# A change to a kernel

A Trainium2 kernel in raw Bass. Each change is traced through the code before it is run; then its result is given, and at the end why.

## The inputs

From the reference program:

~~~python
D_MODEL = 1024
BATCH = 1
SEQ = 1024
DEPTH = 1
D_MIX = D_MODEL
POOL_WIDTH = D_MIX // 4
POOL_WINDOWS = (2, 4, 8, 16)
N_POOL_GROUPS = len(POOL_WINDOWS)
POOL_GROUP_DIM = POOL_WIDTH // N_POOL_GROUPS
SSD_WIDTH = D_MIX - POOL_WIDTH
SSD_HEAD_DIM = 64
SSD_HEADS = SSD_WIDTH // SSD_HEAD_DIM
SSD_GROUPS = 4
SSD_HEADS_PER_GROUP = SSD_HEADS // SSD_GROUPS
SSD_STATE = 128
SSD_CONV = 4
SSD_CHUNK = 128
SSD_CONV_DIM = SSD_WIDTH + 2 * SSD_GROUPS * SSD_STATE
IN_PROJ_DIM = POOL_WIDTH + SSD_WIDTH + SSD_CONV_DIM + SSD_HEADS
N_EXPERT_GROUPS = 4
EXPERTS_PER_GROUP = 8
N_EXPERTS = N_EXPERT_GROUPS * EXPERTS_PER_GROUP
TOP_K = 2
EXPERT_FF = 512
MOE_BLOCK = 128
NORM_EPS = 1e-6
N_MIXERS = 4
HEAD_DIM = 64
N_Q_HEADS = D_MODEL // HEAD_DIM
N_KV_HEADS = 4
GQA_GROUP = N_Q_HEADS // N_KV_HEADS
ATTN_Q_DIM = N_Q_HEADS * HEAD_DIM
ATTN_KV_DIM = N_KV_HEADS * HEAD_DIM
ATTN_IN_DIM = ATTN_Q_DIM + 2 * ATTN_KV_DIM
SWA_WINDOW = 128
SWA_BLOCK = 128
MOBA_BLOCK = 256
def setup_inputs(seed=0):
    out = dict(first_inputs(seed))
    for name, value in second_inputs(seed + 1).items():
        if name != "x":
            out[name + "_2"] = value
    return out
def setup_inputs(seed=0):
    import zlib
    import numpy as np
    out = dict(_drawn_inputs(seed))
    spreads = {}
    factors = {'b_group': 6.06,
     'b_router': 4.984,
     'norm_mix_2': 5.799,
     'norm_ffn_2': 4.076,
     'swa_sinks_2': 31.464}
    for name, (base, spread) in spreads.items():
        noise = np.random.default_rng([zlib.crc32(name.encode()), seed]).standard_normal(out[name].shape)
        drawn = base * np.exp(spread * noise) if base else spread * noise
        out[name] = __import__('jax').numpy.asarray(drawn.astype(out[name].dtype))
    for name, factor in factors.items():
        out[name] = (out[name] * factor).astype(out[name].dtype)
    return out
~~~

## The kernel

This version passes the check below. Parts that the changes do not touch are left out, as marked.

~~~python
from contextlib import ExitStack, contextmanager
import concourse.bass as bass
from concourse import mybir
import numpy as np
ALU = mybir.AluOpType
ACT = mybir.ActivationFunctionType
AX = mybir.AxisListType
F32 = mybir.dt.float32
F32R = mybir.dt.float32r
I32 = mybir.dt.int32
P = 128
T = 1024
D = 1024
KT = D // P
NT = T // P
HALF = 512
POOL_T, SSD_T, CONV_T = 2, 6, 14
CONV = 4
HEADS, HD, GROUPS, STATE = 12, 64, 4, 128
HPG = HEADS // GROUPS
CH = 128
NCH = T // CH
EG, EPG = 4, 8
NE = EG * EPG
# ... lines 25 to 30 stand in the diff
NPAIR, RING = UT // 2, 17
FW, YW = FF // CT, D // CT
Q_HEADS, KV_HEADS = 16, 4
FFT = 2816 // P
# ... lines 35 to 44 left out
for _n, _w in (("b_ada", 48), ("conv_w", CONV_T * CONV), ("conv_b", CONV_T), ("d_skip", SSD_T),
               ("pool_scale", POOL_T), ("ssd_norm_w", SSD_T), ("final_norm_w", KT), ("norm_mix", KT),
               ("norm_ffn", KT), ("final_norm", KT), ("router_b", EG + NE), ("sinks", Q_HEADS),
               ("dt_bias", 1), ("a_log", 1)):
    COLS[_n] = slice(_at, _at + _w)
    _at += _w
NCOLS = _at
# ... lines 52 to 58 stand in the diff
class Lane:
    def __init__(self, stage, key):
        self.stage, self.key = stage, key
        self.sem = stage.sem("n_" + key)
# ... lines 63 to 69 left out
    def __call__(self, ins, name=None):
        ins.then_inc(self.sem, 1)
        self.count += 1
        if name:
            self.stage.marks[self.stage.name, self.key, name] = (self.count, self.per, self.trips if self.i is not None else 0)
# ... lines 75 to 78 left out
    def loop(self, trips):
        key = (self.stage.name, self.key, "loop", self.loops)
# ... lines 81 to 91 left out
class Stage:
# ... lines 93 to 103 left out
    def sb(self, name, shape, dt=F32):
        return self.ctx.enter_context(self.nc.sbuf_tensor(f"{self.name}_{name}", shape, dt))
    def ps(self, name, shape, dt=F32):
        return self.ctx.enter_context(self.nc.psum_tensor(f"{self.name}_{name}", shape, dt))
# ... lines 108 to 112 left out
    def wait(self, eng, lane, name, i=None):
        count, per, trips = self.counts.get((self.name, lane.key, name), (CREDIT + 1, 0, 0))
        if trips and i is None:
            i = trips - 1
        eng.wait_ge(lane.sem, count + per * i if trips and per else count)
# ... lines 118 to 128 left out
    def wait(self, e, name, step):
        e.wait_ge(self.sem[name], step + (self.lead + 1))
class Gemm:
    def __init__(self, st, kt=KT, psum=True):
        self.st = st
# ... lines 134 to 143 left out
    def load(self, sp, i, base, b, src, kt=KT):
        sp.wait_ge(self.s_split, 2 * i + (base + b + 1))
        sp.dma_start(self.raw[:, b, 0:kt * P], src).then_inc(self.s_loaded[b], 16)
    def split(self, pool, i, base, b, kt=KT):
# ... lines 148 to 153 left out
        pool.tensor_tensor(lo, raw, hi.bitcast(F32), ALU.subtract).then_inc(self.s_split, 1)
    def first(self, sp=None, by=None, srcs=()):
        for b in range(2):
            if sp:
                sp.dma_start(self.raw[:, b, :], srcs[b]).then_inc(self.s_loaded[b], 16)
            if by:
# ... lines 160 to 165 left out
                by.tensor_tensor(self.lo[:, b, :], self.raw[:, b, :], self.hi[:, b, :].bitcast(F32), ALU.subtract).then_inc(self.s_split, 1)
# ... lines 167 to 169 left out
    def mult(self, pe, i, base, b, xh, xl, kt=KT, hs=(0, HALF), before=None, to=None):
# ... lines 171 to 189 left out
class Kernel:
    def __init__(self, nc, ins, out, counts, marks):
        self.nc, self.ins, self.out, self.counts, self.marks = nc, ins, out, counts, marks
    def warm(self, e, bank, n):
        for _ in range(n):
            m = e.matmul(bank[:, 0:3 * P], self.const("ident"), self.consts[:, 0:3 * P], start=True, stop=True)
        return m
# ... lines 197 to 201 left out
    def build(self, upto=None):
        nc = self.nc
        with ExitStack() as ctx:
            sb = lambda n, s, d=F32: ctx.enter_context(nc.sbuf_tensor(n, s, d))
            self.cols = sb("cols", [P, NCOLS])
            self.consts = sb("consts", [P, NEARLY])
# ... lines 208 to 221 left out
            with self.stage("moew") as self.weights:
                self.raw = self.weights.sb("raw", [P, RING, 2 * D])
                self.xg, self.idx = self.weights.sb("xg", [P, D]), self.weights.sb("idx", [P, 1], I32)
                self.s_w = [self.weights.sem(f"w{p}") for p in range(UT // 2)]
# ... lines 226 to 236 left out
    def const(self, name, rows=P):
        at = CONSTS[name]
        if at.start >= NEARLY:
            return self.late[0:rows, at.start - NEARLY:at.stop - NEARLY]
        return self.consts[0:rows, at]
    def rstd(self, st, sq_sum, total, rstd, name="rstd", after=None):
        def pe(e):
            after(e)
            for h in range(0, T, HALF):
                m = e.matmul(total[:, h:h + HALF], self.const("ones"), sq_sum[:, h:h + HALF], start=True, stop=True)
            st.pe(m, name + "_sum")
# ... lines 248 to 290 left out
    def sum_squares(self, st, sq, acc, ready, each=lambda e, k: None):
# ... lines 292 to 307 left out
    def modulation(self, st, wa, silu_c, s_wa, first, trips, per=3):
        s_ada = st.sem("ada")
        def load(e, i):
            for k in range(per):
                e.wait_ge(s_ada, per * i + (k + 1))
                e.dma_start(wa[k], self.ins["w_ada"][per * i + (first + k)]).then_inc(s_wa[k], 16)
        def dve(e, i):
            for k in range(per):
                e.wait_ge(s_wa[k], 16 * i + 16)
                e.scalar_tensor_tensor(wa[k], wa[k], 1.0, silu_c[:, :], ALU.mult, ALU.mult,
                                       accum_out=self.mod[:, bass.ds(per * i + (first + k), 1)]).then_inc(s_ada, 1)
# ... lines 319 to 327 left out
    def mixer_in(self):
# ... lines 329 to 331 left out
        PAD, NB, WA = 16, 4, 5
# ... lines 333 to 336 left out
        order = [t for k in range(KT) for t in (KT + k, k)] + [2 * KT, 2 * KT + 1, 46, 47]
        with self.stage("in") as st:
# ... lines 339 to 360 left out
            turned = {("raw", t): (turn, mixes)[(t + t // NB) % 2] for t in range(NT)}
            spread = {q: (turn, mixes)[q] for q in range(2)}
# ... lines 363 to 367 left out
            with st.block() as blk:
                @blk.sync
                def _(e):
                    def tokens(t):
                        e.dma_start(xtok[:, t, :], ins["x"][t]).then_inc(s_x[t], 16)
                    def ada(n):
                        if n >= WA:
                            e.wait_ge(s_first_ada, n - WA + 1)
                        e.dma_start(first_wa[:, n % WA, :], ins["w_ada"][order[n]]).then_inc(s_first_wa[n % WA], 16)
# ... lines 377 to 381 left out
                    e.dma_start(self.consts[:, :], ins["consts"][:, 0:NEARLY]).then_inc(s_cols, 16)
# ... lines 383 to 424 left out
                def _(e):
# ... lines 426 to 469 left out
                    ident = self.consts[0:HEADS, 0:HEADS]
                    for src, at in ((0, 0), (1, HALF)):
                        st.wait(e, st.dve, "dt" if src == 0 else "dta")
# ... lines 473 to 499 left out
                def _(e):
# ... lines 501 to 517 left out
                    def spread_out(q):
                        st.wait(e, st.pe, f"spread{q}")
# ... lines 520 to 598 left out
                def _(e):
# ... lines 600 to 604 left out
                    ones = slice(KT, 2 * KT)
# ... lines 606 to 609 left out
                    def ada(n):
                        e.wait_ge(s_first_wa[n % WA], 16 * (n // WA) + 16)
                        e.scalar_tensor_tensor(first_wa[:, n % WA, :], first_wa[:, n % WA, :], 1.0, silu_c, ALU.mult, ALU.mult,
                                               accum_out=self.mod[:, order[n]:order[n] + 1]).then_inc(s_first_ada, 1)
# ... lines 614 to 621 left out
                        st.dve(e.tensor_tensor(diag[q].rearrange("p (t n) -> p t n", n=P), self.const("ident").unsqueeze(1).to_broadcast([P, NB, P]),
                                               root[:, NB * q:NB * q + NB].unsqueeze(2).to_broadcast([P, NB, P]), ALU.mult), f"diag{q}")
# ... lines 624 to 627 left out
                    def scaled(n):
                        h, k = FIRST[n]
                        st.wait(e, st.act, f"spread{h}")
# ... lines 631 to 676 left out
                    e.wait_ge(s_first_ada, len(order))
# ... lines 678 to 715 left out
                    for src, dst in ((0, self.dt_tok), (1, dta_tok)):
                        st.wait(e, st.pe, f"dt_turned{src}")
# ... lines 718 to 720 left out
                    for j in range(POOL_T):
# ... lines 722 to 734 left out
                        for half, src in ((0, s), (1, r)):
                            rows = slice(64 * half, 64 * half + 64)
# ... lines 737 to 748 left out
    def ssd(self):
# ... lines 750 to 753 left out
        with self.stage("ssd") as st:
# ... lines 755 to 765 left out
            cb, bt, idle = (st.ps(n, [P, HALF]) for n in ("cb", "bt", "idle"))
            s_fill, s_zeros, s_state0, s_skip = (st.sem(n) for n in ("fill", "zeros", "state0", "skip"))
            s_row = [st.sem(f"row{b}") for b in range(3)]
            spread = lambda e, c: e.wait_ge(s_row[c % 3], 16 * (c // 3) + 16)
# ... lines 770 to 783 left out
            with st.block() as blk:
                @blk.sync
                def _(e):
                    for c in range(NCH):
# ... lines 788 to 795 left out
                        if c == 3:
                            e.wait_ge(s_zeros, 1)
                            with e.Fori(2 * T // P, NGRP) as i:
                                e.dma_start(self.y_dram[bass.ds(i * P, P), :].rearrange("p (a d) -> p a d", a=2), zeros.unsqueeze(1).to_broadcast([P, 2, HALF])).then_inc(s_fill, 16)
# ... lines 800 to 802 left out
                    e.wait_ge(s_fill, 16 * (NGRP - 2 * T // P))
                @blk.gpsimd
                def _(e):
                    steps.start(e, "pool")
                    d_skip = self.cols[:, COLS["d_skip"]]
                    e.tensor_tensor(skip[:, :, :], self.const("ident").unsqueeze(1).to_broadcast([P, SSD_T, P]),
                                    d_skip.unsqueeze(2).to_broadcast([P, SSD_T, P]), ALU.mult).then_inc(s_skip, 1)
# ... lines 810 to 815 left out
                def _(e):
# ... lines 817 to 822 left out
                    def turn_b(c):
                        wait(e, "btok", c - 1)
                        for g in range(GROUPS):
                            k = e.transpose(bt[:, g * P:(g + 1) * P], xbc[:, B0 + g, cols(c)], self.const("ident"))
# ... lines 827 to 844 left out
                                    k = e.matmul(xy[HD * j:HD * (j + 1), at], w[:, (h + j) * HD:(h + j + 1) * HD], x[:, (h + j) * CH:(h + j + 1) * CH],
                                                 start=False, stop=last)
                        done(k, "y")
# ... lines 848 to 854 stand in the diff
                        if c + 1 < NCH:
                            decays(c + 1)
                        outputs(c)
# ... lines 858 to 868 left out
                def _(e):
                    steps.start(e, "act")
                    e.preload_act_table(ACT.Exp)
                    def exps(c):
                        b, row = c % 2, ce[c % 3]
                        spread(e, c)
# ... lines 875 to 951 left out
    def mixer_out(self):
# ... lines 953 to 955 left out
        with self.stage("mixout") as st:
# ... lines 957 to 970 left out
            with st.block() as blk:
# ... lines 972 to 989 left out
                        st.pool(e.tensor_scalar(wide[:, k, :], self.const("ones"), shift[:, k:k + 1], None, ALU.mult), "wide")
# ... lines 991 to 995 left out
                def _(e):
# ... lines 997 to 1005 left out
                    def spread(j):
                        if j:
                            st.wait(e, st.dve, f"normed1{j - 1}")
                        for q in range(2):
                            for h in range(2):
                                rows = slice(64 * h + 32 * q, 64 * h + 32 * q + 32)
# ... lines 1012 to 1072 left out
                def _(e):
# ... lines 1074 to 1076 left out
                    def split(b):
                        e.wait_ge(g.s_first, b + 1)
                        e.tensor_tensor(g.lo[:, b, :], self.w_first[:, b, :], g.hi[:, b, :].bitcast(F32), ALU.subtract).then_inc(g.s_split, 1)
# ... lines 1080 to 1088 left out
                    for n, (h, j) in enumerate(steps):
                        st.wait(e, st.pe, f"spread{j}")
# ... lines 1091 to 1107 left out
                    st.dve(e.tensor_copy(self.lg, logits[:, 0:NT * R]))
        self.keep.close()
    def tables(self, sb):
# ... lines 1111 to 1117 stand in the diff
        self.lg = self.w_route[:, :, :].rearrange("p k r -> p (k r)")
    def route(self):
        ins, nc, x = self.ins, self.nc, self.x
        R, NB = EG + NE, NGRP + 2
        with self.stage("route") as st:
            htok = lambda t: self.raw[:, 2 * NPAIR + t // 2, t % 2 * D:(t % 2 + 1) * D]
            root = st.sb("root", [P, NT])
# ... lines 1125 to 1131 stand in the diff
                n = int(np.prod(shape))
                if name not in W:
                    W[name] = st.sb(name, [P, n])
                a = W[name][:, 0:n]
                if len(shape) == 2:
                    return a.rearrange("p (a b) -> p a b", b=shape[1])
                if len(shape) == 3:
                    return a.rearrange("p (a b c) -> p a b c", b=shape[1], c=shape[2])
                return a
# ... lines 1141 to 1146 stand in the diff
                def _(e):
                    e.dma_start(self.late[:, :], ins["consts"][:, NEARLY:NCONST]).then_inc(s_late, 16)
                    for n in range(2 * NPAIR):
                        o, p = n // NPAIR, n % NPAIR
                        if o:
                            e.wait_ge(self.s_w[p], 16 * o)
                        e.dma_start(self.raw[:, n, :].rearrange("p (a d) -> p a d", a=2), self.expert_pair(o, p)).then_inc(self.s_w[p], 16)
                    e.wait_ge(s_h, 16 * NT)
                    for n in range(2 * NPAIR, RING):
                        o, p = n // NPAIR, n % NPAIR
                        e.wait_ge(self.s_w[p], 16 * o)
                        e.dma_start(self.raw[:, n, :].rearrange("p (a d) -> p a d", a=2), self.expert_pair(o, p)).then_inc(self.s_w[p], 16)
                    e.wait_ge(self.s_spill, 16 * KT)
                @blk.tensor
                def _(e):
                    st.pe.start(e)
                    for t in range(NT):
                        m = e.matmul(small[:, t:t + 1], self.acc_sq[:, t * P:(t + 1) * P], self.const("ones")[:, 0:1], start=True, stop=True)
                    st.pe(m, "sums")
                    def turn(t):
                        if t >= 2:
                            st.wait(e, st.act, f"htok{t - 2}")
                        for k in range(KT):
                            m = e.transpose(turned[t % 2][:, k * P:(k + 1) * P], x[:, k, t * P:(t + 1) * P], self.const("ident"))
                        st.pe(m, f"turned{t}")
                    for t in range(6):
                        turn(t)
                    st.wait(e, st.dve, "chosen")
                    e.matmul(ranks[:, 0:NT * NE], self.const("before"), both, start=True, stop=True)
                    m = e.matmul(ranks[:, NT * NE:2 * NT * NE], self.const("ones"), both, start=True, stop=True)
# ... lines 1177 to 1182 stand in the diff
                        m = e.matmul(small[:, NT:NT + NB], one_p[:, n, :], one_g[:, n, :], start=(n == 0), stop=(n == 2 * NT - 1))
                    st.pe(m, "rows")
                    st.wait(e, st.dve, "expert")
                    m = e.matmul(small[0:1, P:2 * P], expert, self.const("ident"), start=True, stop=True)
                    st.pe(m, "expert_row")
                @blk.scalar
                def _(e):
# ... lines 1190 to 1194 left out
                    for t in range(NT):
                        st.wait(e, st.pe, f"turned{t}")
                        st.act(e.activation(htok(t), turned[t % 2][:, :], ACT.Copy, scale=root[:, t:t + 1]), f"htok{t}")
# ... lines 1198 to 1204 left out
                def _(e):
                    st.wait(e, st.dve, "rows")
                    e.tensor_copy(self.idx[:, :], self.rows[:, 0:1]).then_inc(self.s_idx, 1)
# ... lines 1208 to 1210 left out
                    e.indirect_dma_start(out=self.xg[:, :], out_offset=None, in_=self.h_dram,
                                         in_offset=bass.IndirectOffsetOnAxis(ap=self.idx[:, 0:1], axis=0)).then_inc(self.s_g, 16)
                @blk.vector
                def _(e):
                    dve = st.dve
                    dve.start(e)
                    def do(ins, name=None):
                        dve(ins, name)
                        dve.settle()
                    def over(a, *shape):
                        return a.to_broadcast([P, *shape])
                    iota8 = self.const("iota8")
# ... lines 1223 to 1229 left out
                    PADS = NE // 2
                    run = [buf(f"run{b}", PADS + NE) for b in range(2)]
# ... lines 1232 to 1242 left out
                    do(e.tensor_tensor(g_exp, lg[:, :, 0:EG], over(g_most.unsqueeze(2), NT, EG), ALU.subtract), "g_arg")
                    el = lg[:, :, EG:].rearrange("p t (g x) -> p t g x", g=EG)
                    prod, within = buf("prod", NT, EG, EPG), buf("within", NT, EPG)
                    g_wide = over(g_one.unsqueeze(3), NT, EG, EPG)
                    do(e.tensor_tensor(prod, el, g_wide, ALU.mult))
                    do(e.tensor_reduce(within, prod.rearrange("p t g x -> p t x g"), AX.X, ALU.add))
                    one, most = [buf(f"one{k}", NT, EPG) for k in range(2)], [buf(f"most{k}", NT) for k in range(2)]
# ... lines 1250 to 1252 left out
                    do(e.tensor_tensor(e_exp, most[1], most[0], ALU.subtract), "e_arg")
                    hot = [buf(f"hot{k}", NT, EG, EPG) for k in range(2)]
                    for k in range(2):
                        do(e.tensor_tensor(hot[k], over(one[k].unsqueeze(2), NT, EG, EPG), g_wide, ALU.mult))
                    flat = [buf(f"hot{k}", NT * NE) for k in range(2)]
                    do(e.tensor_tensor(both, flat[0], flat[1], ALU.add), "chosen")
                    st.wait(e, st.pe, "ranked")
                    rank, tot = buf("rank", NT, NE), one_p[:, NT:NT + 2, :].rearrange("p a b -> p (a b)").rearrange("p (t x) -> p t x", x=NE)
                    upto, cnt = buf("prod", NT, NE), buf("cnt", NE)
                    do(e.tensor_copy(tot, ranks[:, NT * NE:2 * NT * NE].rearrange("p (t x) -> p t x", x=NE)))
                    do(e.memset(upto[:, 0, :], 0.0))
                    for t in range(1, NT):
# ... lines 1265 to 1282 stand in the diff
                        do(e.tensor_reduce(slot[:, k * NT:(k + 1) * NT], buf(f"hot{k}", NT, NE), AX.X, ALU.add))
                    in_block, blocks = buf("in_block", 2 * NT), buf("blocks", 2 * NT)
                    do(e.tensor_scalar(blocks, slot, 1.0 / P, -(P - 1) / (2.0 * P), ALU.mult, ALU.add))
                    do(e.tensor_scalar(blocks, blocks, ROUND, -ROUND, ALU.add, ALU.add))
                    do(e.scalar_tensor_tensor(in_block, blocks, -float(P), slot, ALU.mult, ALU.add))
                    do(e.tensor_tensor(one_g, over(blocks.unsqueeze(2), 2 * NT, NB), over(self.const("iota128")[:, 0:NB].unsqueeze(1), 2 * NT, NB), ALU.is_equal))
                    for k in range(2):
                        c = slice(k * NT, (k + 1) * NT)
                        do(e.tensor_tensor(one_g[:, c, :], one_g[:, c, :], over(self.const("tokid").unsqueeze(2), NT, NB), ALU.mult))
                        do(e.tensor_tensor(one_p[:, c, :], over(in_block[:, c].unsqueeze(2), NT, P), over(self.const("iota128").unsqueeze(1), NT, P), ALU.is_equal), f"one_p{k}")
                    ended = buf("ended", NE)
                    do(e.tensor_scalar(ended, end, self.const("tokid")[:, 0:1], None, ALU.is_le))
                    do(e.tensor_reduce(expert, ended, AX.X, ALU.add))
                    do(e.tensor_scalar(expert, expert, float(NE - 1), None, ALU.min), "expert")
                    do(e.tensor_copy(self.slots[:, :], slot))
                    do(e.tensor_copy(self.end_of[:, :], end))
                    begun, ng = buf("begun", NGRP), buf("ng", 1)
                    do(e.tensor_tensor(begun, over(end[:, NE - 1:NE], NGRP), self.const("group_steps"), ALU.is_gt))
                    do(e.tensor_reduce(ng, begun, AX.X, ALU.add))
# ... lines 1302 to 1304 left out
                    do(e.tensor_copy(self.rows[:, :], small[:, NT:NT + NB]), "rows")
                    do(e.tensor_copy(self.expert_of[0:1, :], small[0:1, P:P + NTAB]))
                    psum_, den = buf("g_sum", NT), buf("den", NT)
                    st.wait(e, st.act, "g_exp")
                    do(e.tensor_reduce(psum_, g_exp, AX.X, ALU.add))
                    st.wait(e, st.act, "e_exp")
                    do(e.tensor_scalar(den, e_exp, 1.0, None, ALU.add))
                    do(e.tensor_tensor(den, den, psum_, ALU.mult))
                    do(e.reciprocal(self.gates[:, 0:NT], den))
# ... lines 1314 to 1320 stand in the diff
        UP_ACT, LATE_ACT = ((2, 2),), ((), ((7, 1),))
        DOWN = {"dve": (8, 2), "act": (10, 2)}
        KC = FW // P
        with self.stage("moe") as st:
# ... lines 1325 to 1329 left out
            hu = [st.ps(f"hu{b}", [P, HALF]) for b in range(2)]
            yp = [st.ps(f"y{b}", [P, HALF]) for b in range(2)]
            xturn, aturn = st.ps("xturn", [P, D]), st.ps("aturn", [P, HALF])
            s_copied = [st.sem(f"copied{p}") for p in range(NPAIR)]
# ... lines 1334 to 1338 left out
            ngroups = lambda e: e.value_load(self.groups[0:1, 0:1], min_val=0, max_val=NGRP - 1)
            expert = lambda e, v: e.value_load(self.expert_of[0:1, bass.ds(v, 1)], min_val=0, max_val=NE - 1)
            place = lambda o, p: (NPAIR * o + p) % RING
            landed = lambda o, t, n: raw[:, bass.ds(place(o, t // 2), 1), D * (t % 2):D * (t % 2 + n)].rearrange("p a d -> p (a d)")
            flat = lambda w, t, n: w[:, t:t + n, :].rearrange("p t d -> p (t d)")
            rows = lambda j: slice(TOK * j, TOK * (j + 1))
            def copy_up(e, k, v, pieces, o, then=lambda: None):
                for n_, (t, n) in enumerate(pieces):
                    e.wait_ge(s_w[t // 2], 16 * o + 16)
                    e.wait_ge(s_upfree, KT * v + (t + n))
                    e.nop(nofuse=True)
                    to, src = flat(wup, t, n), landed(o, t, n)
# ... lines 1351 to 1354 left out
            def copy_down(e, k, v, o):
                t, n = DOWN[k]
                e.wait_ge(s_w[t // 2], 16 * o + 16)
                e.wait_ge(s_downfree, FF // P * v + (t - KT + n))
                e.nop(nofuse=True)
                to, src = flat(wdown, t - KT, n), landed(o, t, n)
                m = e.activation(to, src, ACT.Copy) if k == "act" else e.tensor_copy(to, src)
                m.then_inc(s_copied[t // 2], n)
            def copy_x(e, k, g):
# ... lines 1364 to 1366 left out
                for j in half:
                    to, src = xt[:, j, :], xturn[:, j * P:(j + 1) * P]
                    if k == "dve":
                        m = e.tensor_scalar(to, src, scale[:, j:j + 1], shift[:, j:j + 1], ALU.mult, ALU.add)
                    else:
                        m = e.activation(to, src, ACT.Identity, bias=shift[:, j:j + 1], scale=scale[:, j:j + 1])
                m.then_inc(s_xt[k], 1)
# ... lines 1374 to 1394 stand in the diff
                    e.wait_ge(s_upfree, KT * CT * n + KT * (CT + 1))
                    e.dma_start(self.x[:, :, :], self.xt_dram).then_inc(self.s_spill, 16)
                @blk.gpsimd
                def _(e):
                    n = ngroups(e)
                    def gather(g):
                        e.nop(nofuse=True)
                        e.tensor_copy(idx[:, :], self.rows[:, g:g + 1] if isinstance(g, int) else self.rows[:, bass.ds(g, 1)]).then_inc(s_idx, 1)
                        e.wait_ge(s_idx, g + 1)
                        e.nop(nofuse=True)
                        e.indirect_dma_start(out=xg[:, :], out_offset=None, in_=self.h_dram,
                                             in_offset=bass.IndirectOffsetOnAxis(ap=idx[:, 0:1], axis=0)).then_inc(s_g, 16)
# ... lines 1407 to 1411 left out
                    with e.Fori(0, NGRP - 1) as i:
# ... lines 1413 to 1471 left out
                def _(e):
# ... lines 1473 to 1482 left out
                    def send(v, u):
                        e.wait_ge(s_yout, v + 3)
                        e.dma_start(self.y_dram[bass.ds(TOK * v, TOK), :].rearrange("t (j c) -> j t c", j=CT), ysb[:, u, :]).then_inc(s_sent[u], 16)
                    def group(g, unit, first=False):
                        x = {} if first else {-1: expert(e, unit(-1))}
                        for u in range(CT):
# ... lines 1489 to 1497 left out
                            def more():
# ... lines 1499 to 1522 left out
                def _(e):
# ... lines 1524 to 1532 left out
                    def group(g, unit, first=False):
                        x = {} if first else {-1: expert(e, unit(-1))}
                        for u in range(CT):
# ... lines 1536 to 1542 left out
                            def more():
# ... lines 1544 to 1560 left out
    def middle(self):
# ... lines 1562 to 1564 left out
        HT = NT // 2
# ... lines 1566 to 1569 left out
        with self.stage("mid") as st:
# ... lines 1571 to 1574 left out
            rows = [self.acc_sq[:, :].rearrange("p (r t) -> p r t", r=2), st.sb("rows1", [P, 2, HALF])]
            weigh = st.sb("weigh", [P, KT, 2])
            small, root, fold = st.sb("small", [P, 2, 2 * HT]), st.sb("root", [P, 2, 2 * HT]), st.sb("fold", [P, KT])
            diag = st.sb("diag", [P, HT, P])
            turned = [st.ps(f"turned{b}", [P, D]) for b in range(2)]
            sums, spread = st.ps("sums", [P, HALF]), st.ps("spread", [P, HALF])
# ... lines 1581 to 1585 left out
            with st.block() as blk:
# ... lines 1587 to 1598 left out
                def _(e):
                    def gather(n):
                        if n >= HT + 2:
                            st.wait(e, st.pe, f"turned{n - 2}")
                        for k in range(2):
                            at = n + NT * k
                            e.indirect_dma_start(out=ys(k, n), out_offset=None, in_=self.y_dram,
                                                 in_offset=bass.IndirectOffsetOnAxis(ap=self.slots[:, at:at + 1], axis=0)).then_inc(s_g[n], 16)
# ... lines 1607 to 1620 left out
                def _(e):
                    st.pe.start(e)
                    e.sem_inc(g.s_mult, 2)
                    def turn(n):
# ... lines 1625 to 1627 left out
                        for k in range(KT):
                            m = e.transpose(turned[n % 2][:, k * P:(k + 1) * P], ys(0, n)[:, k * P:(k + 1) * P], self.const("ident"))
                        st.pe(m, f"turned{n}")
# ... lines 1631 to 1637 left out
                    def spread_rows(h, r):
                        st.wait(e, st.dve, f"diag{h}{r}")
                        if (h, r) == (0, 1):
                            st.wait(e, st.pe, "warm")
                        else:
                            st.wait(e, st.act, {(0, 0): "rows01", (1, 1): "rows00", (1, 0): "rows11"}[h, r])
                        for t in range(HT):
                            m = e.matmul(spread[:, t * P:(t + 1) * P], self.const("ones"), diag[:, t, :], start=True, stop=True)
# ... lines 1646 to 1656 stand in the diff
                    square_sums(1)
                    product(0, 0, lambda k: st.wait(e, st.dve, f"lo0{k}"))
                    square_sums(2)
# ... lines 1660 to 1685 left out
                def _(e):
# ... lines 1687 to 1706 left out
                    def row(h, r):
                        st.wait(e, st.pe, f"spread{h}{r}")
# ... lines 1709 to 1732 left out
                def _(e):
# ... lines 1734 to 1744 left out
                    def add(n):
                        st.wait(e, st.pe, f"turned{n}")
# ... lines 1747 to 1775 left out
                            st.dve(e.tensor_scalar(diag[:, t, :], self.const("ident"), root[:, h, at:at + 1], None, ALU.mult), f"diag{h}{r}")
                    def evict(h, j):
                        g.ready(e, j // 2, QKV * h, j % 2)
                        if j == 0:
                            st.wait(e, st.act, f"rows{h}1")
                        g.empty(e.tensor_tensor(self.qkv[:, j, half(h)], g.acc[j % 2][:, :], rows[h][:, 1, :], ALU.mult))
                    def renorm(h, k):
                        if k == 0:
                            st.wait(e, st.act, f"rows{h}0")
# ... lines 1785 to 1821 left out
    def attention(self):
        qkv, QT, G4 = self.qkv, Q_HEADS * HD // P, Q_HEADS // KV_HEADS
        K0, V0, NU, NP = QT, QT + 2, NT * KV_HEADS // 2, 6
        with self.stage("att") as st:
# ... lines 1826 to 1830 left out
            small = lambda name: st.sb(name, [P, KV_HEADS, G4])
# ... lines 1832 to 1834 left out
            tp, op = st.ps("turned", [P, 2 * HALF]), st.ps("o", [P, 2 * HALF])
# ... lines 1836 to 1851 left out
            with st.block() as blk:
                @blk.gpsimd
                def _(e):
                    start(e, "pool")
                    for u in range(NU):
                        for j, g in both(u):
                            wait(e, "rden", u)
                            wait(e, "turned", g - 2)
                            e.nop(nofuse=True)
                            done(e.tensor_tensor(heads(diag[j % 2]), self.const("ident").unsqueeze(1).to_broadcast([P, G4, P]),
                                                 rden[:, j, :].unsqueeze(2).to_broadcast([P, G4, P]), ALU.mult), "diag")
# ... lines 1863 to 1913 left out
                def _(e):
# ... lines 1915 to 1925 left out
                    def odd(u):
                        wait(e, "turned", both(u)[1][1])
# ... lines 1928 to 1938 left out
                    for u in range(NU):
# ... lines 1940 to 1945 left out
                        else:
                            wait(e, "turned", both(u)[0][1])
# ... lines 1948 to 1956 left out
                def _(e):
# ... lines 1958 to 1961 left out
                    def score(u):
                        n = u // 2
                        wait(e, "scores", u)
                        for j, g in both(u):
                            wait(e, "turned", g - NP)
# ... lines 1967 to 1994 left out
                    for u in range(NU):
# ... lines 1996 to 1999 left out
                        wait(e, "turned", both(u)[0][1])
# ... lines 2001 to 2009 left out
    def tail(self):
        x, acc_sq, ins = self.x, self.acc_sq, self.ins
        ah, al = self.xh, self.xl
        HT, LASTW = NT // 2, FF_PARTS[-1]
        with self.stage("ff") as st:
# ... lines 2015 to 2020 left out
            turned = [total, st.ps("turned", [P, D])]
# ... lines 2022 to 2034 left out
            with st.block() as blk:
                @blk.sync
                def _(e):
# ... lines 2038 to 2048 left out
                    with e.Fori(0, KT // 2) as i:
                        for b in range(2):
                            g.load(e, i, b_half, b, down[-1][2 * i + b], kt=LASTW)
# ... lines 2052 to 2066 left out
                        with e.Fori(0, KT if n == len(parts) - 1 else KT // 2) as i:
                            for b in range(2):
                                g.split(e, i, b_down, b, kt=w)
                @blk.tensor
# ... lines 2071 to 2077 stand in the diff
                    for n, w, at, b_up, b_down in parts:
                        if n == 0:
                            g.mult(e, 0, b_up, 0, yh, yl, before=lambda k: st.wait(e, st.dve, f"y_lo{k % 2}", k // 2))
# ... lines 2081 to 2091 left out
                    def token_sums(h):
                        st.wait(e, st.dve, f"sum{h}{KT - 1}")
                        for t in range(HT):
                            at = P * (HT * h + t)
                            m = e.matmul(g.acc[0][:, HALF + t:HALF + t + 1], acc_sq[:, at:at + P], self.const("ones")[:, 0:1], start=True, stop=True)
                        st.pe(m, f"token_sums{h}")
                    def turn(t):
                        h, at = t // HT, P * t
                        st.wait(e, st.act, f"z{h}{KT - 1}")
                        if t == 1:
                            st.wait(e, st.pe, "warm")
# ... lines 2103 to 2120 left out
                def _(e):
# ... lines 2122 to 2140 left out
                    def out(t):
                        st.wait(e, st.pe, f"turned{t}")
# ... lines 2143 to 2229 left out
def layout(a):
# ... lines 2231 to 2246 left out
    cols[:, COLS["d_skip"]] = per_tile(np.repeat(a["d_skip"][0], HD))
# ... lines 2248 to 2253 left out
    cols[:, COLS["router_b"]] = np.concatenate([a["b_group"][0], a["b_router"][0]])[None]
# ... lines 2255 to 2257 left out
    k = np.arange(P)
    consts = np.zeros((P, NCONST), f)
    consts[:, CONSTS["ident"]] = np.eye(P)
    consts[:, CONSTS["ones"]] = 1
    consts[:, CONSTS["upto"]] = k[:, None] <= k[None]
    consts[:, CONSTS["before"]] = k[:, None] < k[None]
    window = np.array([[2, 4], [8, 16]])[:, k // 64].T
    consts[:, CONSTS["pool_first"]] = (window[:, :, None] / np.minimum(np.arange(1, 17), window[:, :, None])).reshape(P, 32)
    consts[:, CONSTS["pool_inv"]] = 1.0 / window
    consts[:, CONSTS["iota8"]] = np.arange(8)
# ... lines 2268 to 2273 stand in the diff
    ok = (d >= 0) & (d < P)
    wpool = np.zeros((P, POOL_T, P), f)
    for g in range(4):
        wpool[64 * (g % 2):64 * (g % 2) + 64, g // 2, 64 * (g % 2):64 * (g % 2) + 64] = a["w_pool"][0, g]
    down = a["ffn_w_down_2"][0]
    at = np.cumsum((0,) + FF_PARTS) * P
    return {
        "cols": cols, "consts": consts, "member": member,
        "member_t": np.tile(np.ascontiguousarray(member.transpose(2, 1, 0)), (4, 1, 1)),
        "dist": np.stack([np.where(ok, -d, 0), np.where(ok, 0, -BIG)], 1).astype(f),
        "x": np.ascontiguousarray(a["x"][0]).reshape(NT, P, D),
        "w_ada": np.ascontiguousarray(a["w_ada"][0].T).reshape(-1, P, D),
        "c_rows": np.tile(a["c"][0].reshape(1, D), (P, 1)),
        "w_in": tiles(np.concatenate([xbc, dt, pad, u, z], axis=1)),
        "w_pool": wpool,
        "w_out": tiles(a["w_out"][0]),
        "w_route": np.ascontiguousarray(np.concatenate([a["w_group"][0], a["w_router"][0]], 1).reshape(KT, P, EG + NE).transpose(1, 0, 2)),
        "w13": np.ascontiguousarray(a["w13"][0]), "w2": np.ascontiguousarray(a["w2"][0]),
# ... lines 2292 to 2313 left out
~~~

## The check

Each version is built for the chip and then run in the instruction-level simulator with its race detector on. The run must end, and the outputs must be finite and agree with the reference within bounds. A version can fail by a data race, a semaphore race, a deadlock, NaN or inf, wrong values, a read of memory that it has not written, or a refusal by the build. The simulator fills memory that was never written with NaN and refuses most reads of bytes that still belong to an earlier tile. The race detector takes semaphore waits and drains, with what follows from them, as order. Queue order serves between TensorE's matmuls and transposes, except in the row-tile case below; on another engine it does not order a compute instruction's write after an earlier compute instruction's read, whatever the distance. It also counts as data races, when nothing orders them, two engines on one PSUM bank and 32-partition quadrant, reads included; two matmuls from different row tiles of one tiling mode into one bank and quadrant; and two Pool instructions in which different Q7 cores both read or both write the same 16 partitions, the cores being counted from each operand's start partition. A wait on an engine's compute instruction covers its earlier compute instructions. Most reads of SBUF or PSUM bytes last written under another tensor's name are refused, padding included.

## Change 1, to the kernel above

~~~diff
--- before.py
+++ after.py
@@ -25,6 +25,7 @@
 FF = 512
 TOK = 32
 CT = P // TOK
+EARLY = 3
 NGRP = -(-(2 * T // TOK + NE - 1) // CT)
 NTAB = NGRP * CT + CT
 UT = KT + FF // P
@@ -52,7 +53,8 @@
 CONSTS = {}
 _at = 0
 for _n, _w in (("ident", P), ("ones", P), ("upto", P), ("pool_first", 32), ("pool_inv", 2), ("before", P),
-               ("iota8", 8), ("iota128", P), ("group_steps", NGRP), ("tokid", NT)):
+               ("iota8", 8), ("iota128", P), ("group_steps", NGRP), ("tokid", NT),
+               ("prio", NE), ("rank_at", NE)):
     CONSTS[_n] = slice(_at, _at + _w)
     _at += _w
 NCONST, NEARLY = _at, CONSTS["before"].start
@@ -848,7 +850,7 @@
                     turn_x(0)
                     turn_b(0)
                     decays(0)
-                    self.warm(e, idle[:, :], 20)
+                    self.warm(e, idle[:, :], 8)
                     e.wait_ge(s_state0, 1)
                     e.wait_ge(s_skip, 1)
                     for c in range(NCH):
@@ -1111,7 +1113,7 @@
         self.slots = sb("slots", [P, 2 * NT], I32)
         self.gates = sb("gates", [P, 2 * NT])
         self.expert_of = sb("expert_of", [P, NTAB], I32)
-        self.end_of = sb("end_of", [P, NE], I32)
+        self.end_of, self.order = sb("end_of", [P, NE], I32), sb("order", [P, NE], I32)
         self.groups = sb("groups", [P, 1], I32)
         self.rows = sb("rows", [P, NGRP + 2], I32)
         self.w_route, self.b_route = sb("w_route", [P, KT, EG + NE]), sb("b_route", [P, EG + NE])
@@ -1125,7 +1127,7 @@
             self.late, s_late = st.sb("late", [P, NCONST - NEARLY]), st.sem("late")
             one_p = st.sb("one_p", [P, 2 * NT, P])
             turned = [st.ps(f"turned{b}", [P, D]) for b in range(2)]
-            ranks, small = st.ps("ranks", [P, HALF]), st.ps("small", [P, HALF])
+            ranks, small, queue = (st.ps(n, [P, HALF]) for n in ("ranks", "small", "queue"))
             s_h = st.sem("h")
             W = {}
             def buf(name, *shape):
@@ -1141,6 +1143,7 @@
             both, one_g = buf("both", NT * NE), buf("one_g", 2 * NT, NB)
             g_exp, e_exp = buf("g_exp", NT, EG), buf("e_exp", NT)
             expert = buf("expert", 1)
+            units_p, at_p, start_p = buf("units_p", P)[0:NE, :], buf("at_p", NE)[0:NE, :], buf("start_p", NE)[0:NE, :]
             lg = self.lg.rearrange("p (t r) -> p t r", r=R)
             with st.block() as blk:
                 @blk.sync
@@ -1177,6 +1180,13 @@
                     st.pe(m, "ranked")
                     for t in range(6, NT):
                         turn(t)
+                    st.wait(e, st.dve, "at")
+                    e.matmul(queue[:, 0:NE], units_p, at_p, start=True, stop=True)
+                    m = e.matmul(queue[0:1, NE:2 * NE], self.const("tokid", rows=NE)[:, 0:1], at_p, start=True, stop=True)
+                    st.pe(m, "queue")
+                    st.wait(e, st.dve, "start")
+                    m = e.matmul(queue[:, 2 * NE:3 * NE], self.const("ones", rows=NE), start_p, start=True, stop=True)
+                    st.pe(m, "starts")
                     for n in range(2 * NT):
                         if n % NT == 0:
                             st.wait(e, st.dve, f"one_p{n // NT}")
@@ -1265,18 +1275,33 @@
                         do(e.tensor_tensor(upto[:, t, :], upto[:, t - 1, :], tot[:, t - 1, :], ALU.add))
                     do(e.tensor_tensor(cnt, upto[:, NT - 1, :], tot[:, NT - 1, :], ALU.add))
                     do(e.tensor_tensor(rank, ranks[:, 0:NT * NE].rearrange("p (t x) -> p t x", x=NE), upto, ALU.add))
-                    nb = run[0][:, PADS:]
+                    nb, key, cut = buf("nb", NE), buf("key", NE), buf("cut", NE)[0:NE, :]
+                    ident_p = self.const("ident", rows=NE)[:, 0:NE]
+                    own, more, units, starts = (buf(n, 1)[0:NE, :] for n in ("own", "more", "units", "starts"))
+                    do(e.scalar_tensor_tensor(key, cnt, float(NE), self.const("prio"), ALU.mult, ALU.add))
+                    do(e.tensor_tensor(cut, key[0:NE, :], ident_p, ALU.mult))
+                    do(e.tensor_reduce(own, cut, AX.X, ALU.add))
+                    do(e.tensor_scalar(cut, key[0:NE, :], own, None, ALU.is_gt))
+                    do(e.tensor_reduce(more, cut, AX.X, ALU.add))
+                    do(e.tensor_scalar(at_p, self.const("rank_at", rows=NE), more, None, ALU.is_equal))
                     do(e.tensor_scalar(nb, cnt, 1.0 / TOK, (TOK - 1) / (2.0 * TOK), ALU.mult, ALU.add))
                     do(e.tensor_scalar(nb, nb, ROUND, -ROUND, ALU.add, ALU.add))
-                    blocks_of = buf("nb", NE)
-                    do(e.tensor_copy(blocks_of, nb))
+                    do(e.tensor_tensor(cut, nb[0:NE, :], ident_p, ALU.mult))
+                    do(e.tensor_reduce(units, cut, AX.X, ALU.add))
+                    do(e.tensor_scalar(units_p, self.const("ones", rows=NE), units, None, ALU.mult), "at")
+                    st.wait(e, st.pe, "queue")
+                    do(e.tensor_copy(run[0][:, PADS:], queue[:, 0:NE]))
                     for n, w in enumerate((1, 2, 4, 8, 16)):
                         a, o = run[n % 2], run[1 - n % 2]
                         do(e.tensor_tensor(o[:, PADS:], a[:, PADS:], a[:, PADS - w:PADS - w + NE], ALU.add))
                     end, start = run[1][:, PADS:], buf("start", NE)
-                    do(e.tensor_tensor(start, end, blocks_of, ALU.subtract))
-                    do(e.tensor_scalar(start, start, float(TOK), None, ALU.mult))
-                    do(e.tensor_tensor(rank, rank, over(start.unsqueeze(1), NT, NE), ALU.add))
+                    do(e.tensor_tensor(start, end, queue[:, 0:NE], ALU.subtract))
+                    do(e.tensor_tensor(cut, start[0:NE, :], at_p, ALU.mult))
+                    do(e.tensor_reduce(starts, cut, AX.X, ALU.add))
+                    do(e.tensor_scalar(start_p, ident_p, starts, float(TOK), ALU.mult, ALU.mult), "start")
+                    st.wait(e, st.pe, "starts")
+                    do(e.tensor_tensor(rank, rank, over(queue[:, 2 * NE:3 * NE].unsqueeze(1), NT, NE), ALU.add))
+                    do(e.tensor_copy(self.order[0:1, :], queue[0:1, NE:2 * NE]))
                     slot = buf("slot", 2 * NT)
                     for k in range(2):
                         do(e.tensor_tensor(flat[k], flat[k], buf("rank", NT * NE), ALU.mult))
@@ -1314,7 +1339,8 @@
                     do(e.tensor_tensor(self.gates[:, NT:], self.gates[:, 0:NT], e_exp, ALU.mult))
     def expert_pair(self, x, p):
         src, at = (self.ins["w13"], 2 * P * p) if p < KT // 2 else (self.ins["w2"], 2 * P * (p - KT // 2))
-        return src[x, at:at + 2 * P, :].rearrange("(a p) d -> p a d", p=P)
+        rows = src[x, at:at + 2 * P, :] if isinstance(x, int) else src[bass.ds(x, 1), at:at + 2 * P, :].rearrange("o r d -> (o r) d")
+        return rows.rearrange("(a p) d -> p a d", p=P)
     def experts(self):
         raw, s_w = self.raw, self.s_w
         UP_DVE = (((0, 2), (4, 2), (6, 2)), ((0, 2), (4, 2), (6, 1)))
@@ -1374,21 +1400,22 @@
             with st.block() as blk:
                 @blk.sync
                 def _(e):
-                    def load(x, p, was, gone):
+                    def load(x, p, was, gone, source):
                         e.wait_ge(s_copied[was], 2 * gone)
                         e.nop(nofuse=True)
                         e.wait_ge(s_w[p], 16 * x)
                         at = place(x, p)
                         dst = raw[:, at, :] if isinstance(at, int) else raw[:, bass.ds(at, 1), :].rearrange("p o d -> p (o d)")
-                        e.dma_start(dst.rearrange("p (a d) -> p a d", a=2), self.expert_pair(x, p)).then_inc(s_w[p], 16)
+                        e.dma_start(dst.rearrange("p (a d) -> p a d", a=2), self.expert_pair(source, p)).then_inc(s_w[p], 16)
                     def ended(x):
                         return e.value_load(self.end_of[0:1, x:x + 1] if isinstance(x, int) else self.end_of[0:1, bass.ds(x, 1)], min_val=1, max_val=NTAB)
-                    load(2, NPAIR - 1, 0, ended(0))
+                    load(2, NPAIR - 1, 0, ended(0), 2)
                     with e.Fori(0, NE - 3) as i:
                         gone = ended(i)
+                        source = e.value_load(self.order[0:1, bass.ds(i + 3, 1)], min_val=0, max_val=NE - 1)
                         for p in range(NPAIR - 1):
-                            load(i + 3, p, p + 1, gone)
-                        load(i + 3, NPAIR - 1, 0, ended(i + 1))
+                            load(i + 3, p, p + 1, gone, source)
+                        load(i + 3, NPAIR - 1, 0, ended(i + 1), source)
                     n = ngroups(e)
                     for p in range(KT // 2):
                         e.wait_ge(s_copied[p], 2 * CT * n + 2 * (CT + 1))
@@ -1646,11 +1673,11 @@
                         st.pe(m, f"spread{h}{r}")
                     def product(h, j, before=None):
                         g.mult(e, j // 2, QKV * h, j % 2, self.xh, self.xl, hs=(HALF * h,), before=before, to=0)
-                    st.pe(self.warm(e, spread[:, :], 24))
+                    st.pe(self.warm(e, spread[:, :], 11))
                     turn(0)
-                    self.warm(e, spread[:, :], 2)
+                    self.warm(e, spread[:, :], 1)
                     turn(1)
-                    st.pe(self.warm(e, spread[:, :], 2), "warm")
+                    st.pe(self.warm(e, spread[:, :], 1), "warm")
                     turn(2)
                     square_sums(0)
                     turn(3)
@@ -2071,7 +2098,7 @@
                 def _(e):
                     st.pe.start(e)
                     e.sem_inc(g.s_mult, 2)
-                    st.pe(self.warm(e, turned[1][:, 0:HALF], 6), "warm")
+                    st.pe(self.warm(e, turned[1][:, 0:HALF], 3), "warm")
                     with e.Fori(0, KT // 2) as i:
                         for b in range(2):
                             g.mult(e, i, 0, b, self.xh, self.xl)
@@ -2268,6 +2295,10 @@
     consts[:, CONSTS["iota128"]] = np.arange(P)
     consts[:, CONSTS["group_steps"]] = np.arange(NGRP) * CT
     consts[:, CONSTS["tokid"]] = k[:, None] + P * np.arange(NT)
+    e = np.arange(NE)
+    consts[:, CONSTS["prio"]] = NE - 1 - e + (e < EARLY) * (4.0 - e) * 1e5
+    place = [r if r < EARLY else EARLY + (8 * (r - EARLY) + 7) % (NE - EARLY) for r in range(NE)]
+    consts[:, CONSTS["rank_at"]] = np.argsort(place)
     group = np.arange(SSD_T * P).reshape(SSD_T, P) // (SSD_T * P // GROUPS)
     member = (group.T[:, :, None] == np.arange(32)).astype(f)
     d = P + k[:, None] - np.arange(2 * P)[None]
~~~

### Trace

1. The hunks in order:
   - `EARLY = 3` is a new constant.
   - `CONSTS` gains `prio` and `rank_at`, 32 columns each, in the late part.
   - ssd warm count goes from 20 to 8 on bank `idle`.
   - `tables` adds `self.order`, [128, 32] I32.
   - Route adds PSUM tensor `queue` and buffers `units_p`, `at_p`, `start_p`.
   - PE gains three matmuls with marks `queue` and `starts`, and waits on `at` and `start`.
   - DVE sorts the experts and computes ends and starts in queue positions.
   - `expert_pair` takes a runtime index.
   - `load` takes `source`, read from `self.order`.
   - Middle warm counts become 11, 1, 1; the tail's becomes 3.
   - `layout` fills the two constants.

2. Constants. `late` is sized `NCONST - NEARLY` and loaded from `consts[:, NEARLY:NCONST]`, so the new 64 columns arrive with the old ones. `const("rank_at", rows=NE)` takes the late branch and gives 32 rows. Does DVE wait for `s_late`? That wait is in left-out lines, ahead of `iota8` users; the new reads come later on the same engine. PE reads `tokid` after `at`, which lies behind DVE reads of `prio` from the same DMA, so the order carries over.

3. Sort keys. `key = cnt * 32 + prio`. Top-2 choices of a token are distinct, so `cnt` is at most 1024 and contributes at most 32768.
   - Expert 0 has at least 400031.
   - Expert 1 lies in 300030 to 332798.
   - Expert 2 lies in 200029 to 232797.
   - The others are at most 32768 + 28.
   
   All are integers below 2^24 and exact in the fp32 ALU. Equal counts are separated by `31 - e`, so ties cannot occur. Experts 0, 1, 2 always get ranks 0, 1, 2.

4. Permutation. `place[r]` is r for r < 3, else 3 + (8(r-3)+7) % 29. Rank 3 goes to 10, rank 4 to 18, rank 31 to 3 + 231 % 29 = 3 + 28 = 31. Since 8 and 29 are coprime it is a bijection on 3..31. `argsort` inverts it, so `rank_at[j]` is the rank at position j. `at_p[p, j]` is 1 exactly where expert p sits at position j.

5. Per-partition values. `cnt` is the same on every partition because the totals came through `ones`. `key[0:NE] * ident_p` summed on X gives `own[p] = key[p]`; `is_gt` against `own` and the sum gives expert p's rank. `more`, `units` and `starts` are [32, 1] fp32 scalars from partition 0. All inputs start in quadrant 0, and each result passes through `do`, which settles before the next read. `cut` is reused only after a settled read.

6. Matmul shapes.
   - `units_p` [32,128] with `at_p` [32,32] gives [128,32]: `queue[:, 0:NE]` holds the units of the expert at each position on all partitions.
   - `tokid` [32,1] with `at_p` gives [1,32] into `queue[0:1, NE:2*NE]`: the expert id, since tokid column 0 is p.
   - `ones` [32,128] with the diagonal `start_p` gives [128,32], the start by expert.
   
   Every entry is a sum with one nonzero term. All contract partitions 0..31, the same row tile, so queue order suffices on PE.

7. Does a `start=True` in one bank lose data of the earlier product? The Trainium skill's PSUM page states that the flag clears written bits over the bank and quadrants and leaves data. None of the three accumulates further, so the cleared bits cost nothing. The accumulating group for rows is in `small`, a separate bank, and begins after them; `turned` (2 x 2 banks), `ranks`, `small`, `queue` come to seven of eight banks.

8. Bank conflict on `queue`. DVE reads `queue[:, 0:NE]` twice: the copy to `run[0]`, then `end - queue`. PE's third matmul waits for `start`, marked on `start_p`, later than both reads. DVE then waits for `starts` before reading `2*NE:3*NE` and the order row. PE's next writes go to `small`. No two engines meet in that bank.

9. Deadlock. PE order is turn(6), turn(7), wait `at`, `queue`, wait `start`, `starts`, then `one_p0`. The turns wait for ACT `htok4` and `htok5`. The printed ACT htok steps wait on PE turns 4 and 5, already issued. DVE marks `at`, waits `queue`, marks `start`, waits `starts`, then marks `one_p0`. The chain alternates without a cycle on the printed lines. ACT's left-out neighbours cannot be traced.

10. The scan. `run[0][:, PADS:]` now comes from PSUM, while the pads are zeroed in left-out lines as before, at columns untouched here. Five passes (1, 2, 4, 8, 16) end in `run[1]`, matching `end = run[1][:, PADS:]`. `start = end - units` by position, multiplied by `at_p` and summed to expert p's start, times 32. `rank` is indexed by expert and adds the start by expert, so slots are consistent. The largest start is near 3040, exact.

11. Meaning of `expert_of`. It counts `ended`, now over positions, and so yields a position. The moe stage uses it in `landed(o, ...)`, `place(o, p)` and `16 * o + 16`: ring order, also positions. Positions 0..2 are loaded in route as `expert_pair(o, p)` and here as `load(2, 5, ..., 2)`; step 3 makes position equal expert there.

12. Ring reuse. Position x piece p occupies (6x+p) % 17, the place of position x-3 piece p+1. For x=3, p=0: 18 % 17 = 1, piece 1 of position 0, guarded by `s_copied[1] >= 2*ended(0)`. For x=3, p=5: 23 % 17 = 6, piece 0 of position 1, guarded by `ended(1)`. x=31 uses `ended(28)` and `ended(29)`. `end_of` is by position, so the guards still match. `min_val=1` on the first end rests on expert 0 having a token, as position 0 did before.

13. `source`. i runs 0..28, so the reads cover order[3..31], all written by `tensor_copy(self.order[0:1, :], queue[0:1, NE:2*NE])` in row 0, with values 0..31. That DVE copy is in the previous block, where `end_of` is also written. `src[bass.ds(x, 1), at:at + 2*P, :]` has shape [1,256,D]; merging the size-one leading dimension leaves stride D, the form `landed` uses on a partial row. Bounds hold: 31 is the last expert.

14. Space. The route buffers add roughly 1.4 KiB and `order` 128 bytes; the total cannot be formed from printed lines. Names `own`, `more`, `units`, `starts`, `key`, `cut` meet no printed clash, and `nb` was already a buffer of 32.

15. Warm counts. `self.warm(...)` still returns a matmul for every count of at least 1, and marks named `warm` remain. No wait depends on the number of warm matmuls. In `layout`, the new `e` and `place` are not reread in printed lines.

16. Weighing. The riskiest access is PE's third write to bank `queue` beside DVE reads, closed by `st.wait(e, st.dve, "start")`. The riskiest meaning change, position against expert id, is closed by `source` and the key offsets for the first three. The remaining doubt is the runtime-index access pattern and space. The forecast is a pass.

Verdict before the run: it passes the check (chance of passing: 85 in 100).

### Result

The version passed the check.

## Why change 1 passed

A near version failed with a data race:

~~~text
PsumBankConflict: PSUM bank conflict (core 0): PE WRITE(route_queue) and the earlier DVE READ(route_queue) both use PSUM bank 6, partitions 0-31, and nothing orders them: the earlier instruction is DVE instruction #382 and engine PE is only synchronized with DVE instructions through #381.
Prior Instruction I-3875 : DVE TensorCopy wait:S[route_n_dve]>=461 out=[dt.int32@order_set:[[32, 1], [1, 32]]] in=[dt.float32@route_queue_set+32:[[512, 1], [1, 32]]]  update:S[route_n_dve]++1
[cut]
~~~

From that version to this one:

~~~diff
--- before.py
+++ after.py
@@ -1300,7 +1300,7 @@
                     do(e.tensor_reduce(starts, cut, AX.X, ALU.add))
                     do(e.tensor_scalar(start_p, ident_p, starts, float(TOK), ALU.mult, ALU.mult), "start")
-                    do(e.tensor_copy(self.order[0:1, :], queue[0:1, NE:2 * NE]))
                     st.wait(e, st.pe, "starts")
                     do(e.tensor_tensor(rank, rank, over(queue[:, 2 * NE:3 * NE].unsqueeze(1), NT, NE), ALU.add))
+                    do(e.tensor_copy(self.order[0:1, :], queue[0:1, NE:2 * NE]))
                     slot = buf("slot", 2 * NT)
                     for k in range(2):
~~~

The order most easily broken is on the PSUM tensor `queue`: PE writes it in two rounds and DVE reads it between them. The second round, the `self.const("ones", rows=NE), start_p` matmul, waits only for the mark `start`, on the `tensor_scalar` that writes `start_p`. That wait covers DVE's earlier instructions, among them both reads of `queue[:, 0:NE]`, and nothing later.

Here `self.order[0:1, :]` is copied after `st.wait(e, st.pe, "starts")`. The PE write has then ended, and no later PE instruction writes `queue`.

The near version had the copy after the mark and before the wait. Its message gives DVE #382, the TensorCopy into `order_set`, with PE synchronized through #381; #381 is by the code the `start` instruction. The message cuts off the PE instruction; it is likely the `start_p` matmul. It writes columns 64 to 95 while the copy reads 32 to 63, so only the shared bank 6 and partitions 0-31 collide.

The deciding rule is that two engines on one bank and 32-partition quadrant need an order, even at disjoint columns. It comes from the message and the stated check. The Trainium skill's PSUM page agrees for trn2, with wrong data possible. The near version on a chip: not run.

The trace in hindsight. The forecast was right. Step 8 decided it: `start` lies after both reads of columns 0 to 31, and the order row is read after `starts`. The near version keeps the first of these two orders and breaks the second.

Of step 14's "roughly 1.4 KiB" for the route buffers, `key`, `cut`, `at_p`, `start_p`, four single columns and `units_p` make 260 floats, 1040 bytes. With 256 bytes in `late` that is 1296, about 1.27 KiB before padding.

Steps 2, 9 and 10 rested partly on left-out lines: the `s_late` wait, ACT's neighbours and the zeroed pads. The pass settles these for the simulated run, along with the space and the runtime-index access pattern that step 16 left in doubt.

To carry over. When a read of a PSUM bank is added between two rounds of matmuls into it, check that the read lies before the mark the next matmul waits for, or after the reader's wait for that matmul; disjoint columns do not help.
